# A change to a kernel

A Trainium2 kernel in raw Bass. Each change is traced through the code before it is run; then its result is given, and at the end why.

## The inputs

From the reference program:

~~~python
D_MODEL = 1024
BATCH = 1
SEQ = 512
DEPTH = 1
DEC_BATCH = 8
DEC_SEQ = 8
PAST_LEN = 4096
PAGE_SIZE = 128
H_R = 4
DK_R = 128
DV_R = 256
QK_R = H_R * DK_R
V_R = H_R * DV_R
H_M = 4
DH_M = 256
W_M = H_M * DH_M
CONV_W = 4
N_KEYS = 128
N_EXPERTS = N_KEYS * N_KEYS
P_HEADS = 8
P_DKEY = 256
P_HALF = P_DKEY // 2
P_TOPK = 16
P_BLOCK = 256
CHUNK = 128
ROPE_BASE = 10000.0
EPS = 1e-6
IN_SIZES = (QK_R, QK_R, V_R, V_R, W_M, W_M, W_M, H_M, H_M, D_MODEL, D_MODEL)
IN_WIDTH = 2 * QK_R + 2 * V_R + 3 * W_M + 2 * H_M + 2 * D_MODEL
kernel_name = 'hybrid_retention_mlstm_peer_step'
_drawn_inputs = setup_inputs
def setup_inputs(seed: int = 0) -> dict:
    key = jax.random.key(seed)
    ks = jax.random.split(key, 32)
    f32 = jnp.float32
    def nrm(k, shape, scale):
        return jax.random.normal(k, shape, f32) * scale
    def gain(k, shape):
        return 1.0 + 0.01 * jax.random.normal(k, shape, f32)
    return {
        'x_prompt': nrm(ks[0], (BATCH, SEQ, D_MODEL), 1.0),
        'x_sample': nrm(ks[1], (DEC_BATCH, DEC_SEQ, D_MODEL), 1.0),
        'state_ret': nrm(ks[2], (DEPTH, DEC_BATCH, H_R, DK_R, DV_R), 2.0),
        'state_mlstm_C': nrm(ks[3], (DEPTH, DEC_BATCH, H_M, DH_M, DH_M), 0.5),
        'state_mlstm_n': nrm(ks[4], (DEPTH, DEC_BATCH, H_M, DH_M), 0.5),
        'state_mlstm_m': nrm(ks[5], (DEPTH, DEC_BATCH, H_M), 1.0),
        'state_conv': nrm(ks[6], (DEPTH, DEC_BATCH, CONV_W - 1, W_M), 1.0),
        'norm1_g': gain(ks[7], (DEPTH, D_MODEL)),
        'w_in': nrm(ks[8], (DEPTH, D_MODEL, IN_WIDTH), D_MODEL ** -0.5),
        'b_i': nrm(ks[9], (DEPTH, H_M), 0.1),
        'b_f': 3.0 + nrm(ks[10], (DEPTH, H_M), 0.5),
        'conv_w': nrm(ks[11], (DEPTH, CONV_W, W_M), 0.5),
        'conv_b': nrm(ks[12], (DEPTH, W_M), 0.02),
        'w_mq': nrm(ks[13], (DEPTH, H_M, DH_M, DH_M), DH_M ** -0.5),
        'w_mk': nrm(ks[14], (DEPTH, H_M, DH_M, DH_M), DH_M ** -0.5),
        'ret_norm_g': gain(ks[15], (DEPTH, H_R, DV_R)),
        'mlstm_norm_g': gain(ks[16], (DEPTH, H_M, DH_M)),
        'w_br': nrm(ks[17], (DEPTH, V_R, D_MODEL), V_R ** -0.5),
        'w_bm': nrm(ks[18], (DEPTH, W_M, D_MODEL), W_M ** -0.5),
        'w_out': nrm(ks[19], (DEPTH, D_MODEL, D_MODEL), D_MODEL ** -0.5),
        'norm2_g': gain(ks[20], (DEPTH, D_MODEL)),
        'w_pq': nrm(ks[21], (DEPTH, D_MODEL, P_HEADS * P_DKEY), D_MODEL ** -0.5),
        'sub_keys1': nrm(ks[22], (DEPTH, N_KEYS, P_HALF), P_HALF ** -0.5),
        'sub_keys2': nrm(ks[23], (DEPTH, N_KEYS, P_HALF), P_HALF ** -0.5),
        'expert_u': nrm(ks[24], (DEPTH, N_EXPERTS, D_MODEL), D_MODEL ** -0.5),
        'expert_v': nrm(ks[25], (DEPTH, N_EXPERTS, D_MODEL), P_HEADS ** -0.5),
        'norm_f_g': gain(ks[26], (D_MODEL,)),
    }
def setup_inputs(seed=0):
    import zlib
    import numpy as np
    out = dict(_drawn_inputs(seed))
    spreads = {}
    factors = {'ret_norm_g': 25.065, 'mlstm_norm_g': 28.388, 'norm2_g': 12.685, 'norm_f_g': 31.276}
    for name, (base, spread) in spreads.items():
        noise = np.random.default_rng([zlib.crc32(name.encode()), seed]).standard_normal(out[name].shape)
        drawn = base * np.exp(spread * noise) if base else spread * noise
        out[name] = __import__('jax').numpy.asarray(drawn.astype(out[name].dtype))
    for name, factor in factors.items():
        out[name] = (out[name] * factor).astype(out[name].dtype)
    return out
~~~

## The kernel

This version passes the check below. Parts that the changes do not touch are left out, as marked.

~~~python
import math
import numpy as np
import concourse.bass as bass
from concourse import mybir
from contextlib import ExitStack
F32 = mybir.dt.float32
F32R = mybir.dt.float32r
U32 = mybir.dt.uint32
ACT = mybir.ActivationFunctionType
ALU = mybir.AluOpType
AX = mybir.AxisListType.X
P = 128
D = 1024
KD = D // P
SEQ = 512
NB = 8
# ... lines 17 to 19 left out
NT = NCH + 1
TOK = SEQ + NS
HALF_TOK = TOK // 2
PAST = 4096
H = 4
DK = 128
DV = 256
DH = 256
# ... lines 28 to 38 left out
GRP = 512
# ... lines 40 to 42 left out
C_IF = C_XM + 3 * D
C_GR = C_IF + 2 * H
C_GM = C_GR + D
# ... lines 46 to 48 left out
FIRST, LAST = (0, 1), (2, 3, 4)
FIRST_TOK = len(FIRST) * P
LAST_TOK = TOK - FIRST_TOK
# ... lines 52 to 105 left out
NTAB = _TABLES.shape[1]
COLS = ["norm1_g", "norm2_g", "ret_norm_g", "mlstm_norm_g", "conv_b", "conv_w0", "conv_w1", "conv_w2", "conv_w3"]
class Arena:
    def __init__(self, tensor, words):
        self.tensor, self.words, self.top = tensor, words, 0
# ... lines 111 to 113 left out
    def take(self, *shape, at=None):
        n = int(np.prod(shape))
        if at is None and self.top < self.words < self.top + n:
            self.top = self.words
        a = self.top if at is None else at
        if at is None:
            self.top += n
        if a < self.words:
            assert a + n <= self.words, (a, n, self.words)
            v = self.tensor[:, a:a + n]
        else:
            a -= self.words
            assert a + n <= self.upper_words, (a, n, self.upper_words)
            v = self.upper[:, a:a + n]
        if len(shape) == 1:
            return v
        names = "abcd"[:len(shape)]
        return v.rearrange("p (" + " ".join(names) + ") -> p " + " ".join(names),
                           **{k: s for k, s in zip(names[1:], shape[1:])})
# ... lines 133 to 145 left out
class SplitProducts:
    UK = 2
    U = KD // UK
    def __init__(self, sem, prefix, xs, ws, wf, nf, products, short=None):
        self.short = short
        self.xs, self.ws, self.wf, self.nf, self.products = xs, ws, wf, nf, products
# ... lines 152 to 163 left out
    def load(self, sp, g, u, first, weight):
        if not first or u >= self.nf:
            sp.wait_ge(self.lo, self.U * g + (u + 1 - self.nf))
        sp.dma_start(self.wf[:, u % self.nf], weight[:, u * self.UK:(u + 1) * self.UK, :]).then_inc(self.arrived[u % self.nf], 16)
    def split_hi(self, act, g, u, first, x=None):
# ... lines 169 to 171 left out
        elif not first:
# ... lines 173 to 176 left out
        act.activation(self.ws[:, u % 2, 0], self.wf[:, u % self.nf], ACT.Copy).then_inc(self.hi, 1)
    def split_lo(self, dve, g, u, x=None):
# ... lines 179 to 182 left out
        dve.tensor_tensor(self.ws[:, u % 2, 1], self.wf[:, u % self.nf], self.ws[:, u % 2, 0].bitcast(F32),
                          ALU.subtract).then_inc(self.lo, 1)
    def multiply(self, pe, g, bank, token_major, free, tiles=NT):
        passes = ((0, 0), (0, 1), (1, 0))
        for u in range(self.U):
            pe.wait_ge(self.lo, self.U * g + (u + 1))
            for j in range(tiles if token_major else GRP // P):
# ... lines 190 to 206 left out
def program(nc, I, O):
    with ExitStack() as ctx:
        LOWER = NTAB + len(COLS) * KD + 4 * KD * TOK + NT * H * (DH + 1) + NT * D + NT * 2 * H
        UPPER = 53200 - LOWER
        SPLIT = 2 * KD * TOK + 2 * 2 * SplitProducts.UK * GRP
        A = Arena(ctx.enter_context(nc.sbuf_tensor("lower", [P, LOWER], F32)), LOWER)
        bank = [ctx.enter_context(nc.psum_tensor(f"bank{i}", [P, GRP], F32)) for i in range(8)]
        tab = A.take(NTAB)
        T = {k: tab[:, a:a + n] for k, (a, n) in _WHERE.items()}
        cols = A.take(len(COLS), KD)
        col = {k: cols[:, i, :] for i, k in enumerate(COLS)}
        xnT = A.take(KD, TOK)
        yrT = A.take(KD, TOK)
        BASE = A.top
        held = []
        def sem(name):
            held.append(nc.alloc_semaphore(name=name))
            return held[-1]
        def retire():
            env["finished"] = held[:]
            held.clear()
        def release():
            for s in env["finished"]:
                nc.release_semaphore(s)
        env = dict(nc=nc, I=I, O=O, A=A, bank=bank, T=T, tab=tab, cols=cols, col=col, xnT=xnT, yrT=yrT, sem=sem)
        def plain_upper(stack, name):
            A.set_upper(stack.enter_context(nc.sbuf_tensor(name, [P, UPPER], F32)), UPPER)
        def split_upper(stack, name):
            A.set_upper(stack.enter_context(nc.sbuf_tensor(name, [P, UPPER - SPLIT], F32)), UPPER - SPLIT)
            xs = stack.enter_context(nc.sbuf_tensor(name + "_x_split", [P, 2 * KD * TOK], F32R))
            ws = stack.enter_context(nc.sbuf_tensor(name + "_w_split", [P, 2 * 2 * SplitProducts.UK * GRP], F32R))
            env["xs"] = xs[:, :].rearrange("p (s k t) -> p s k t", s=2, k=KD)
            env["ws"] = ws[:, :].rearrange("p (r s k c) -> p r s k c", r=2, s=2, k=SplitProducts.UK)
        def split_part(stack, name, tokens, uk):
            x_words, w_words = 2 * KD * tokens, 2 * 2 * uk * GRP
            A.set_upper(stack.enter_context(nc.sbuf_tensor(name, [P, UPPER - x_words - w_words], F32)), UPPER - x_words - w_words)
            xs = stack.enter_context(nc.sbuf_tensor(name + "_x_split", [P, x_words], F32R))
            ws = stack.enter_context(nc.sbuf_tensor(name + "_w_split", [P, w_words], F32R))
            env["xs"] = xs[:, :].rearrange("p (s k t) -> p s k t", s=2, k=KD)
            env["ws"] = ws[:, :].rearrange("p (r s k c) -> p r s k c", r=2, s=2, k=uk)
        proj = A.take(NT, 2 * QK_R + 2 * V_R)
        PROJ_END = A.top
        with ExitStack() as upper:
            split_upper(upper, "upper1")
            norm_and_retention_projection(env, proj)
        A.top = PROJ_END
        with ExitStack() as upper:
            plain_upper(upper, "upper2")
            retention(env, proj)
        A.top = BASE
        v = A.take(NT, H, DH + 1)
        o = A.take(NT, D)
        kT = A.take(KD, TOK)
        qT = A.take(KD, TOK)
        gates = A.take(NT, 2 * H)
        assert A.top == LOWER
        with ExitStack() as upper:
            split_upper(upper, "upper3")
            mlstm_projection(env, v, o, kT, qT, gates)
        A.top = LOWER
# ... lines 267 to 272 stand in the diff
        A.top = BASE
        x1 = A.take(NT, D)
        xn2 = A.take(NT, D)
        at_kT, at_qT = BASE + NT * H * (DH + 1) + NT * D, BASE + NT * H * (DH + 1) + NT * D + KD * TOK
        at_xnT, at_yrT = BASE - 2 * KD * TOK, BASE - KD * TOK
        keys = A.take(2, NKEY, at=3 * D)
        flat = lambda t: t.rearrange("p c d -> p (c d)")[:, 0:KD * LAST_TOK].rearrange("p (k t) -> p k t", k=KD)
        yr_last, hm_last = flat(x1[:, len(FIRST):, :]), flat(xn2[:, len(FIRST):, :])
        A.top = LOWER
        with ExitStack() as upper:
            words = split_part(upper, "upper5", FIRST_TOK, 2)
            env["xn2T"] = A.take(KD, FIRST_TOK, at=at_kT)
            env["junk"] = A.take(D, at=at_kT + KD * FIRST_TOK)
            retire()
            early = (A.take(Merge.NF, 1, GRP, at=0), [sem(f"p6m_w_arrived{i}") for i in range(Merge.NF)])
            merge_first(env, hmT, x1, xn2, keys, yr_last, hm_last, early)
            release()
        A.top = LOWER
        with ExitStack() as upper:
            split_part(upper, "upper6", LAST_TOK, 1)
            homes = [None, at_kT + KD * LAST_TOK, at_qT, at_qT + 2 * D, at_yrT, at_yrT + 2 * D, at_xnT, at_xnT + 2 * D]
            env["junk"] = A.take(D, at=2 * D)
            env["kT_low"] = A.take(KD, LAST_TOK, at=at_kT)
            experts(env, x1, xn2, keys, yr_last, hm_last, homes, early)
def transpose_tile(pe, src, ident, banks, n, last_sem, before=None):
    for half in range(2):
        if before:
            before(half)
        for j in range(4):
            k = half * 4 + j
            ins = pe.transpose(banks[half][:, j * P:j * P + n], src[0:n, k * P:(k + 1) * P], ident[0:n, 0:n])
        ins.then_inc(last_sem, 1)
def quarter(b, n):
    return b[:, :].rearrange("p (k t) -> p k t", k=4)[:, :, 0:n]
def norm_and_retention_projection(env, proj):
    nc, I, A, T, bank, sem = (env[k] for k in ("nc", "I", "A", "T", "bank", "sem"))
    xnT, col = env["xnT"], env["col"]
    NF = 4
    wf = A.take(NF, SplitProducts.UK, GRP)
    ms = A.take(NT, 1)
    x, junk = proj[:, :, 0:D], proj[:, 0, D:2 * D]
    NG = proj.shape[2] // GRP
    i0 = _WHERE["ident"][0]
    NALL = (2 * QK_R + V_R) // GRP
    split = SplitProducts(sem, "p1", env["xs"], env["ws"], wf, NF, NT, NALL)
    U = split.U
    tables, ident, loaded = sem("p1_tables"), sem("p1_ident"), [sem(f"p1_x_loaded{c}") for c in range(NT)]
    squares, roots, normed = sem("p1_squares"), sem("p1_roots"), sem("p1_normed")
    turned, kept = sem("p1_turned"), sem("p1_kept")
    copied, own = sem("p1_copied"), sem("p1_own")
    w_in = I["w_in"].rearrange("(k p) c -> p k c", p=P)
    with nc.Block() as block:
        @block.sync
        def _(sp):
            for c in range(NCH):
                sp.dma_start(x[:, c, :], I["x_prompt"][c * P:(c + 1) * P, :]).then_inc(loaded[c], 16)
                if c == 0:
                    sp.dma_start(T["ident"], I["tables"][:, i0:i0 + P]).then_inc(ident, 16)
                    sp.dma_start(env["cols"].rearrange("p a b -> p (a b)"), I["cols"]).then_inc(ident, 16)
            sp.dma_start(x[0:NS, NCH, :], I["x_sample"]).then_inc(loaded[NCH], 16)
            for u in range(U):
                split.load(sp, 0, u, True, w_in[:, :, 0:GRP])
            sp.dma_start(env["tab"][:, 0:i0], I["tables"][:, 0:i0]).then_inc(tables, 16)
            sp.dma_start(env["tab"][:, i0 + P:], I["tables"][:, i0 + P:]).then_inc(tables, 16)
            with sp.Fori(1, NG) as g:
                for u in range(U):
                    split.load(sp, g, u, False, w_in[:, :, bass.ds(g * GRP, GRP)])
            sp.wait_ge(tables, 32)
        @block.scalar
        def _(act):
# ... lines 343 to 350 left out
            def copy_out(g):
                for c in range(len(FIRST) if isinstance(g, int) and g >= NALL else NT):
                    n = rows(c)
                    act.wait_ge(split.steps, split.product_done(g, c))
                    act.activation(proj[0:n, c, bass.ds(g * GRP, GRP)], bank[c][0:n, :], ACT.Copy).then_inc(copied, 1)
# ... lines 356 to 409 left out
def retention(env, proj):
    nc, I, O, A, T, bank, sem = (env[k] for k in ("nc", "I", "O", "A", "T", "bank", "sem"))
    yrT, col = env["yrT"], env["col"]
# ... lines 413 to 417 left out
    S = A.take(H, DV)
# ... lines 419 to 430 left out
    masked, stored = sem("p2_masked"), sem("p2_stored")
# ... lines 432 to 451 left out
    with nc.Block() as block:
        @block.sync
        def _(sp):
            for h in range(H):
                sp.dma_start(SS[:, h], I["state_ret"].rearrange("b h k v -> h k b v")[h]).then_inc(states, 16)
            sp.wait_ge(new_state, NCH * H)
            sp.dma_start(O["ret_p"].rearrange("h k v -> k h v"), S).then_inc(stored, 16)
            for h in range(H):
                sp.wait_ge(new_state, NCH * H + NB * (h + 1))
                sp.dma_start(O["ret_s"].rearrange("b h k v -> h k b v")[h], SS[:, h]).then_inc(stored, 16)
            sp.wait_ge(stored, 16 * (H + 1))
# ... lines 463 to 498 left out
        def _(dve):
# ... lines 500 to 563 left out
            def keep_y(c):
                n = rows(c)
                for half in range(2):
                    dve.wait_ge(yturned, 2 * c + half + 1)
                    k = 4 * half
                    dve.tensor_tensor(yrT[:, k:k + 4, c * P:c * P + n], quarter(bank[7], n),
# ... lines 570 to 666 left out
def mlstm_projection(env, v, o, kT, qT, gates):
    nc, I, O, A, T, bank, sem = (env[k] for k in ("nc", "I", "O", "A", "T", "bank", "sem"))
# ... lines 669 to 673 left out
    NF = 2
    wf = A.take(NF, SplitProducts.UK, GRP)
# ... lines 676 to 688 left out
    products_qk, q_kept, k_kept, stored = (sem("p3_" + n) for n in ("products_qk", "q_kept", "k_kept", "stored"))
    w_in = I["w_in"].rearrange("(k p) c -> p k c", p=P)
    NG = 3 * D // GRP
    XG = D // GRP
    NB4 = GRP // P
    split = SplitProducts(sem, "p3", env["xs"], env["ws"], wf, NF, [NB4] * XG + [NT] * XG + [len(FIRST)] * XG)
# ... lines 695 to 698 left out
    def weight(g):
        return w_in[:, :, C_XM + g * GRP:C_XM + (g + 1) * GRP]
    with nc.Block() as block:
        @block.sync
        def _(sp):
            sp.dma_start(past[0:NB * PAD, :], I["state_conv"]).then_inc(past_read, 16)
            for g in range(NG):
                for u in range(U):
                    split.load(sp, g, u, g == 0, weight(g))
                if g == 0:
                    sp.dma_start(wif, w_in[:, :, C_IF:C_IF + 2 * H]).then_inc(small, 16)
                    sp.dma_start(bias, I["bias"].broadcast_to([P, 2 * H])).then_inc(small, 16)
                    sp.dma_start(wqk[:, 0], I["w_mq"].rearrange("h (k p) e -> p (h k) e", p=P)).then_inc(wqk_in, 16)
                    sp.dma_start(wqk[:, 1], I["w_mk"].rearrange("h (k p) e -> p (h k) e", p=P)).then_inc(wqk_in, 16)
            sp.wait_ge(tail_out, 2)
            sp.dma_start(O["conv_p"], tail_rows[0:PAD, :]).then_inc(stored, 16)
            sp.dma_start(O["conv_s"], tail_rows[PAD:NTAIL, :]).then_inc(stored, 16)
            sp.wait_ge(stored, 32)
        @block.scalar
        def _(act):
# ... lines 719 to 730 left out
            def copy_out(g):
                for c in range(split.products[g]):
# ... lines 733 to 738 left out
                    else:
                        act.activation(o[0:n, c, (g - 2 * XG) * GRP:(g - 2 * XG + 1) * GRP], bank[c][0:n, :], ACT.Sigmoid).then_inc(copied, 1)
# ... lines 741 to 756 left out
        def _(dve):
# ... lines 758 to 795 left out
            for half in range(2):
                dve.wait_ge(tail_turned, half + 1)
                dve.tensor_copy(tail_rows[0:NTAIL, half * GRP:(half + 1) * GRP], bank[5 + half][0:NTAIL, :]).then_inc(tail_out, 1)
# ... lines 799 to 803 left out
        @block.tensor
        def _(pe):
            pe.wait_ge(past_read, 16)
            n = NB * PAD
            for k in range(KD):
                ins = pe.transpose(bank[5][:, k * n:(k + 1) * n], past[0:n, k * P:(k + 1) * P], T["ident"][0:n, 0:n])
            ins.then_inc(past_turned, 1)
            pe.wait_ge(past_in, 1)
            for g in range(NG):
                def free(j, g=g):
                    if 1 <= g < XG:
                        pe.wait_ge(xm_copied, NB4 * (g - 1) + j + 1)
                    elif g == XG:
                        pe.wait_ge(xm_copied, NB4 * (g - 1) + j // 2 + 1)
                    elif g > XG:
                        pe.wait_ge(copied, copies(g - 1) + j + 1)
                split.multiply(pe, g, bank, g >= XG, free, split.products[g])
                if g == XG:
                    pe.wait_ge(xm_copied, KD)
                    pe.wait_ge(small, 32)
                    for c in range(NT):
                        m = rows(c)
                        for k in range(KD):
                            ins = pe.matmul(bank[7][0:m, c * 2 * H:(c + 1) * 2 * H], xnT[:, k, c * P:c * P + m], wif[:, k, :],
                                            start=k == 0, stop=k == KD - 1)
                    ins.then_inc(if_done, 1)
            pe.wait_ge(tail_in, 1)
            for half in range(2):
                for j in range(4):
                    ins = pe.transpose(bank[5 + half][0:NTAIL, j * P:(j + 1) * P], tails[:, half * 4 + j, :], T["ident"])
                ins.then_inc(tail_turned, 1)
            pe.wait_ge(act_out, 1)
            pe.wait_ge(wqk_in, 32)
            pe.wait_ge(if_kept, 1)
            for h in range(H):
                for s, kept in ((0, q_kept), (1, k_kept)):
                    for i in range(2 * EH):
                        e, half = i // 2, i % 2
                        if h:
                            pe.wait_ge(kept, 2 * EH * (h - 1) + i + 1)
                        else:
                            if 4 * s + i < NT:
                                pe.wait_ge(copied, copies(NG))
                            elif 4 * s + i < 7:
                                pe.wait_ge(tail_out, 4 * s + i - 4)
                        for d in range(EH):
                            ins = pe.matmul(bank[4 * s + i][:, 0:HALF_TOK], wqk[:, s, EH * h + d, e * P:(e + 1) * P],
                                            xcT[:, EH * h + d, half * HALF_TOK:(half + 1) * HALF_TOK], start=d == 0, stop=d == EH - 1)
                ins.then_inc(products_qk, 1)
def mlstm(env, v, o, kT, qT, gates):
# ... lines 854 to 859 stand in the diff
    m_last = A.take(2, H)
    top_, mb, u, w_prev, floor_ = A.take(H), A.take(2 * H), A.take(H), A.take(H), A.take(3, H)
    expo, wkd = A.take(2 * H), A.take(2 * H)
    den = A.take(H)
    stats, mv, rstd = A.take(H, 6), A.take(H, 2), A.take(H)
    dA, dM, dW = A.take(H, P), A.take(H, P), A.take(H, P)
# ... lines 866 to 872 stand in the diff
    nT_in, nT_out = A.take(2, NB * H), A.take(2, H + NB * H)
    decm, decB = A.take(NB, H), A.take(NB, H)
    kz = A.take(NB, DH, at=0)
    names = ("small loads0 loads1 stored stored_h0 stored_h1 absolute lf_in lf_done b_done a_done own act_own diagA bcA mx diagM "
             "w_en diagW picked bcM bcW scores kturned expo wkd masked dwT probs qh kw y ycopied kv C_new var root ydone "
             "yturned hm qz kz decm dec_done dec_in n_turned n_in n_out n_out_turned n_out_rows n_col ml "
             "y_s ys_copied kv_s Cs_new").split()
# ... lines 880 to 885 stand in the diff
    sample_y = bank[0][0:NS, P:P + NE]
    def kv_bank(i):
        return bank[4 + i % 4][:, 0:NE]
    def of(c, prompt, sample):
        return sample if c == NCH else prompt
    qTv = qT.rearrange("p (h e) t -> p h e t", h=H)
    with nc.Block() as block:
        @block.gpsimd
        def _(pool):
            for s in env["finished"]:
                pool.sem_clear(s)
        @block.sync
        def _(sp):
            def load(h):
                for e in range(2):
                    sp.dma_start(Cs[:, h % 2, :, e, 0:DH], C_dram[h][:, :, e, :]).then_inc(S[f"loads{h % 2}"], 16)
            sp.dma_start(n_rows[0:NB * H, :], I["state_n"]).then_inc(S["small"], 16)
            for s in range(NB):
                sp.dma_start(m_prev[s * TS:(s + 1) * TS, 1, :], I["state_m"][s:s + 1, :].broadcast_to([TS, H])).then_inc(S["small"], 16)
            load(0)
            load(1)
            for h in range(H):
                for part in range(2):
                    sp.wait_ge(S["Cs_new"], 2 * NB * h + NB * (part + 1))
                    some = slice(part * NB // 2, (part + 1) * NB // 2)
                    for e in range(2):
                        sp.dma_start(C_out[h][:, some, e, :], Cs[:, h % 2, some, e, 0:DH]).then_inc(S[f"stored_h{h % 2}"], 16)
                sp.wait_ge(S["n_col"], h + 1)
# ... lines 914 to 919 stand in the diff
            sp.wait_ge(S["n_out_rows"], 1)
            sp.dma_start(O["n_p"], n_rows[0:H, :]).then_inc(S["stored"], 16)
# ... lines 922 to 930 stand in the diff
            chain = Chain(act, S["act_own"])
            chain.then(act.activation(sp_, z, ACT.Abs))
            chain.then(act.activation(sp_, sp_, ACT.Exp, scale=-1.0))
            act.activation(sp_, sp_, ACT.Ln, bias=1.0).then_inc(S["absolute"], 1)
            def stabiliser_exps(c):
                n = rows(c)
                act.wait_ge(S["mx"], FRONT.index(c) + 1)
                act.activation(w_prev[0:n], u[0:n], ACT.Exp)
                act.activation(floor_[0:n, of(c, c % 2, 2)], mb[0:n, H:2 * H], ACT.Exp, scale=-1.0).then_inc(S["w_en"], 1)
            def weight_exps(c):
                n = rows(c)
                act.wait_ge(S["expo"], FRONT.index(c) + 1)
                act.activation(of(c, wkd, wkd_s)[0:n], expo[0:n], ACT.Exp).then_inc(S["wkd"], 1)
                act.wait_ge(S["masked"], FRONT.index(c) + 1)
                for h in range(H):
                    act.activation(tmp[0:n, h, 0:n], tmp[0:n, h, 0:n], ACT.Exp, bias=a[0:n, c, h:h + 1]).then_inc(S["dwT"], 1)
            def copy_sample_output(h):
                act.wait_ge(S["y_s"], h + 1)
                act.activation(yb_s[0:NS, h], sample_y, ACT.Copy).then_inc(S["ys_copied"], 1)
            def root(c):
                n = rows(c)
                act.wait_ge(S["var"], BACK.index(c) + 1)
                act.activation(rstd[0:n, :], mv[0:n, :, 1], ACT.Sqrt, bias=EPS).then_inc(S["root"], 1)
            for c in (NCH, 0):
                stabiliser_exps(c)
                weight_exps(c)
            copy_sample_output(0)
            for c in range(NCH):
                if c == NCH - 1:
                    root(NCH)
                if c:
                    act.wait_ge(S["ydone"], BACK.index(c - 1) + 1)
                for h in range(H):
                    act.wait_ge(S["y"], H * c + h + 1)
                    act.activation(yb[:, h], bank[6 + h % 2][:, 0:NE], ACT.Copy).then_inc(S["ycopied"], 1)
                if c < NCH - 1:
                    stabiliser_exps(c + 1)
                root(c)
                if c < NCH - 1:
                    weight_exps(c + 1)
                    copy_sample_output(c + 1)
        @block.vector
        def _(dve):
            chain = Chain(dve, S["own"])
            dve.memset(m_prev[:, 0, :], 0.0)
            dve.wait_ge(S["absolute"], 1)
            dve.scalar_tensor_tensor(out=lf, in0=gates[:, :, H:2 * H], scalar=0.0, in1=sp_, op0=ALU.min,
                                     op1=ALU.subtract).then_inc(S["lf_done"], 1)
            dve.wait_ge(S["b_done"], 1)
            dve.tensor_copy(b[:, 0:NCH, :], bank[0][:, 0:NCH * H].rearrange("p (c h) -> p c h", c=NCH))
# ... lines 981 to 1076 left out
            def sample_q(h):
                dve.wait_ge(S[f"loads{h % 2}"], 32 * (h // 2 + 1))
                dve.tensor_copy(Cs[:, h % 2, :, :, DH].rearrange("p b e -> p e b"), n_in_v[:, :, :, h])
# ... lines 1080 to 1089 left out
            def sample_state(h):
                dve.wait_ge(S["y_s"], h + 1)
                for s in range(NB):
                    for e in range(2):
                        dve.wait_ge(S["kv_s"], 2 * NB * h + 2 * s + e + 1)
                        dve.scalar_tensor_tensor(out=Cs[:, h % 2, s, e], in0=Cs[:, h % 2, s, e],
# ... lines 1096 to 1098 left out
                dve.tensor_copy(n_out_v[:, :, :, h], Cs[:, h % 2, :, :, DH].rearrange("p b e -> p e b")).then_inc(S["n_col"], 1)
# ... lines 1100 to 1179 left out
        def _(pe):
# ... lines 1181 to 1235 left out
            def output(c, h):
                out = bank[6 + h % 2][:, 0:NE]
# ... lines 1238 to 1246 left out
            def sample_output(h):
# ... lines 1248 to 1251 left out
                for s in range(NB):
                    for e in range(2):
                        ins = pe.matmul(sample_y, qz[:, e, s], Cs[:, h % 2, s, e], start=False, stop=s == NB - 1 and e == 1)
# ... lines 1255 to 1324 left out
class Merge:
    XG = D // GRP
    NB4 = GRP // P
    NF = 4
    def __init__(self, env, name, tiles, uk, sets, turn_banks, xn, yr, hm, branch, x1, xn2, g_row, lead=None, query=None, early=None):
        I, A, sem = env["I"], env["A"], env["sem"]
        self.tiles, self.UK, self.U, self.turn_banks = tiles, uk, KD // uk, turn_banks
        self.sets, self.operands, self.branch, self.merged, self.query = sets, (xn, yr, hm), branch, branch[0], query
# ... lines 1333 to 1339 left out
        self.x1, self.xn2, self.g_row, self.xn2T, self.junk = x1, xn2, g_row, env["xn2T"], env["junk"]
        self.xs, self.ws, self.ident = env["xs"], env["ws"], env["T"]["ident"]
        self.wf = early[0] if early else A.take(self.NF, uk, GRP)
        self.early = early
# ... lines 1344 to 1348 left out
        w_in = blocks_of(I["w_in"])
        whole = [w_in[:, :, C_GR:C_GR + D], w_in[:, :, C_GM:C_GM + D], blocks_of(I["w_br"]), blocks_of(I["w_bm"]), blocks_of(I["w_out"])]
        w_pq = blocks_of(I["w_pq"])
        queries = [w_pq[:, :, j * GRP:(j + 1) * GRP] for j in range(QG)]
        own_gates = [w_in[:, :, C_QKVG + 2 * QK_R + V_R:C_XM], w_in[:, :, C_XM + 2 * D:C_IF]]
        self.weights = queries[0:self.L]
        self.weights += [own_gates[i // self.XG][:, :, (i % self.XG) * GRP:(i % self.XG + 1) * GRP] for i in range(self.late)]
        self.weights += [whole[g // self.XG][:, :, (g % self.XG) * GRP:(g % self.XG + 1) * GRP] for g in range(5 * self.XG)]
        self.weights += queries[0:self.NG - self.QUERIES]
        self.opened, self.applied = sem(name + "_opened"), sem(name + "_applied")
        self.arrived = early[1] if early else [sem(f"{name}_w_arrived{i}") for i in range(self.NF)]
        (self.hi, self.lo, self.steps, self.xin, self.row, self.sig, self.gated, self.merge, self.own, self.x1_in, self.squares,
         self.roots, self.normed, self.turned, self.xn2T_in, self.kept) = (sem(f"{name}_{n}") for n in (
             "split_hi", "split_lo", "steps", "x", "row", "sigmoids", "gated", "merged", "own", "x1", "squares",
# ... lines 1363 to 1384 left out
    def columns(self, g):
        return FIRST_TOK if g < self.L else self.n
    def load(self, sp, g, u):
        i = self.U * g + u
        if i < self.NF and self.early:
            return
        if i >= self.NF:
            sp.wait_ge(self.lo, i - self.NF + 1)
        sp.dma_start(self.wf[:, u % self.NF], self.weights[g][:, u * self.UK:(u + 1) * self.UK, :]).then_inc(self.arrived[u % self.NF], 16)
    def scalar(self, act):
        m, U, NB4 = self.m, self.U, self.NB4
        def split_hi(g, u):
            act.wait_ge(self.arrived[u % self.NF], 16 * ((U // self.NF) * g + u // self.NF + 1))
# ... lines 1398 to 1405 left out
            act.activation(self.ws[:, u % 2, 0], self.wf[:, u % self.NF], ACT.Copy).then_inc(self.hi, 1)
        def gates(g):
            for j in range(NB4):
                act.wait_ge(self.steps, self.product_done(g, j))
                act.activation(self.branch[(g - self.base) // self.XG][:, (g % self.XG) * NB4 + j, :], self.bank(g, j)[:, 0:self.n],
                               ACT.Sigmoid).then_inc(self.sig, 1)
        def open_gates(g):
            e = g - self.L
            for j in range(NB4):
# ... lines 1415 to 1417 left out
                act.activation(self.branch[0][:, (e % self.XG) * NB4 + j, :], self.bank(g, j)[:, 0:self.n],
                               ACT.Silu if e < self.XG else ACT.Sigmoid).then_inc(self.opened, 1)
        def mean_square(i):
# ... lines 1421 to 1424 left out
            act.activation(self.junk[0:n, :], self.x1[0:n, c, :], ACT.Square, accum_out=self.ms[0:n, c, :]).then_inc(self.squares, 1)
# ... lines 1426 to 1472 left out
    def vector(self, dve):
        m, U, NB4 = self.m, self.U, self.NB4
        chain = Chain(dve, self.own)
        def split_lo(g, u):
# ... lines 1477 to 1482 left out
            dve.tensor_tensor(self.ws[:, u % 2, 1], self.wf[:, u % self.NF], self.ws[:, u % 2, 0].bitcast(F32),
                              ALU.subtract).then_inc(self.lo, 1)
        def times_branch(g):
            which = (g - self.GATES) // self.XG
            for j in range(NB4):
# ... lines 1488 to 1490 left out
                v = self.branch[which][:, k, :]
                dve.tensor_tensor(v, v, self.bank(g, j)[:, 0:self.n], ALU.mult).then_inc(self.gated, 1)
        def apply_gates(g):
            e = g - self.L
            for j in range(NB4):
# ... lines 1496 to 1498 left out
                dve.tensor_tensor(y, y, self.branch[0][:, k, :], ALU.mult).then_inc(self.applied, 1)
        def add_branches(g):
            for j in range(NB4):
                k = (g % self.XG) * NB4 + j
                dve.wait_ge(self.gated, self.XG * NB4 + k + 1)
                dve.tensor_tensor(self.merged[:, k], self.merged[:, k], self.branch[1][:, k], ALU.add).then_inc(self.merge, 1)
        def add_x(g, i):
            c, n = self.tiles[i], rows(self.tiles[i])
            dve.wait_ge(self.steps, self.product_done(g, i))
            x = self.x1[0:n, c, (g % self.XG) * GRP:(g % self.XG + 1) * GRP]
            dve.tensor_tensor(x, x, self.bank(g, i)[0:n, :], ALU.add).then_inc(self.x1_in, 1)
        def normalise(i):
# ... lines 1511 to 1513 left out
            dve.scalar_tensor_tensor(out=self.xn2[0:n, c, :], in0=self.x1[0:n, c, :], scalar=self.ms[0:n, c, :],
                                     in1=self.g_row[0:n, :], op0=ALU.mult, op1=ALU.mult).then_inc(self.normed, 1)
# ... lines 1516 to 1549 left out
    def tensor(self, pe):
# ... lines 1551 to 1567 left out
        def turn(i):
            c = self.tiles[i]
            pe.wait_ge(self.normed, i + 1)
            pe.wait_ge(self.x1_in, m + min(m, 2 * (i + 1)))
            def free_turned(half):
                if i >= 2:
                    pe.wait_ge(self.xn2T_in, 2 * (i - 2) + half + 1)
            transpose_tile(pe, self.xn2[:, c, :], self.ident, self.turn_banks[i % 2], rows(c), self.turned, free_turned)
        def multiply(g, u):
            token_major = self.BRANCHES <= g < self.QUERIES
            pe.wait_ge(self.lo, U * g + u + 1)
            for j in range(self.products(g)):
                if u == 0:
                    free(g, j)
                for kk in range(self.UK):
                    k = u * self.UK + kk
                    for xp, wp in ((0, 0), (0, 1), (1, 0)):
                        flags = dict(start=k == 0 and xp + wp == 0, stop=k == KD - 1 and xp == 1)
                        w = self.ws[:, u % 2, wp, kk]
                        if token_major:
                            n = rows(self.tiles[j])
                            ins = pe.matmul(self.bank(g, j)[0:n, :], self.xs[:, xp, k, j * P:j * P + n], w, **flags)
                        else:
                            n = self.columns(g)
                            ins = pe.matmul(self.bank(g, j)[:, 0:n], w[:, j * P:(j + 1) * P], self.xs[:, xp, k, 0:n], **flags)
                if u == U - 1:
                    ins.then_inc(self.steps, 1)
            if u < U - 1:
                ins.then_inc(self.steps, 1)
        for g in range(self.NG + 1):
            if g == self.BRANCHES:
                yield
            if g == self.QUERIES:
                for s in range(self.norm_steps):
                    if 1 <= s <= m:
                        turn(s - 1)
                    yield
                pe.wait_ge(self.xn2T_in, 2 * m)
            if g == self.NG:
                break
            for u in range(U):
                multiply(g, u)
                yield
class Pace:
    def __init__(self, units):
        self.units, self.done = units, 0
    def until(self, n):
        while self.done < n:
            next(self.units, None)
            self.done += 1
    def all(self):
        for _ in self.units:
            pass
# ... lines 1621 to 1631 stand in the diff
        def _(pool):
            for s in env["finished"]:
                pool.sem_clear(s)
        @block.sync
        def _(sp):
# ... lines 1637 to 1648 stand in the diff
            for u in range(merge.NF):
                sp.dma_start(early[0][:, u], w_pq[:, u:u + 1, 0:GRP]).then_inc(early[1][u], 16)
            sp.wait_ge(moved, 64)
        @block.scalar
        def _(act):
            Pace(merge.scalar(act)).all()
        @block.vector
        def _(dve):
            Pace(merge.vector(dve)).all()
        @block.tensor
        def _(pe):
            Pace(merge.tensor(pe)).all()
def experts(env, x1, xn2, keys, yr_last, hm_last, homes, early):
    nc, I, O, A, T, bank, sem = (env[k] for k in ("nc", "I", "O", "A", "T", "bank", "sem"))
    NDIAG = 4
    AHEAD = 2
    LINKS = 13
    NSLOTS = NGRP * TOPK
    TILE_SLOTS = G_TILE * TOPK
    NROUND = len(FIRST) * G_TILE
    HEAD, BULK_SLOTS, BULK, REST_SLOTS = 8, 192, 160, 82
    table = A.take(NGRP, TOPK)
    gate = A.take(NGRP, TOPK)
    dots, act_, wts = A.take(2, TOPK), A.take(2, TOPK), A.take(2, TOPK)
    QUAD = P // 2
    diag = A.take(NDIAG, QUAD)
    ms = A.take(NT, 1)
    s_left = A.take(2, NKEY)
    vals, picks, picks_f = A.take(2, TOPK), A.take(2, TOPK), A.take(2, TOPK)
    cand, cand_left = A.take(NCAND), A.take(NCAND)
    top_s, top_p = A.take(TOPK), A.take(TOPK)
    at, at_f, found = A.take(2, TOPK), A.take(2, TOPK), A.take(2, TOPK)
    onehot = A.take(2, TOPK, TOPK)
    w, total = A.take(TOPK), A.take(1)
    scores = A.take(NROUND, 2 * NKEY)
    g_row = A.take(D)
    branch = [env["kT_low"], A.take(KD, LAST_TOK)]
    lead_x, env["xn2T"] = env["xn2T"], branch[0]
    junk = env["junk"]
    def query(b):
        return branch[1][:, b, :] if b < PH else branch[0][:, b - PH, :]
    spare = [branch[1].rearrange("p k t -> p (k t)"), junk, g_row]
    def lead_query(b):
        per = [t.shape[1] // FIRST_TOK for t in spare]
        for t, n in zip(spare, per):
            if b < n:
                return t[:, b * FIRST_TOK:(b + 1) * FIRST_TOK]
            b -= n
    scored = sem("p6_scored")
    merge = Merge(env, "p6m", LAST, 1, [bank[2:6]], [bank[2:4], bank[4:6]], env["xnT"][:, :, FIRST_TOK:], yr_last, hm_last,
                  branch, x1, xn2, g_row, lead=(lead_x, lead_query, (scored, NROUND // 2)), query=query, early=early)
# ... lines 1700 to 1721 left out
    own, squares, roots, y_done, stored, doubled = (sem("p6_" + n) for n in ("own", "squares", "roots", "y", "stored", "doubled"))
# ... lines 1723 to 1753 left out
    with nc.Block() as block:
        @block.sync
        def _(sp):
            for g in range(merge.NG):
                for u in range(merge.U):
                    if g == merge.QUERIES and u == merge.NF:
                        sp.wait_ge(merge.normed, len(LAST))
                        sp.dma_start(xn2[NS:P, NCH, :], xn2[0:NS, NCH, :]).then_inc(doubled, 16)
                        sp.dma_start(g_row, I["normf_row"].broadcast_to([P, D])).then_inc(ready, 16)
                    merge.load(sp, g, u)
                if g == merge.base + merge.XG:
                    sp.wait_ge(scored, NROUND // 2)
                    sp.dma_start(g_row, I["norm2_row"].broadcast_to([P, D])).then_inc(merge.row, 16)
                if g == merge.GATES + 1:
                    sp.wait_ge(merge.lo, merge.U * (merge.GATES + 1))
                    for c in LAST:
                        src = I["x_prompt"][c * P:(c + 1) * P, :] if c < NCH else I["x_sample"]
                        sp.dma_start(x1[0:rows(c), c, :], src).then_inc(merge.xin, 16)
            for c in range(NT):
                sp.wait_ge(y_done, c + 1)
                dst = O["y_prompt"][c * P:(c + 1) * P, :] if c < NCH else O["y_sample"]
                sp.dma_start(dst, x1[0:rows(c), c, :]).then_inc(stored, 16)
            sp.wait_ge(doubled, 16)
            sp.wait_ge(stored, 16 * NT)
        @block.gpsimd
        def _(pool):
            numbers = table.bitcast(U32)
            for n in range(NSLOTS):
# ... lines 1782 to 1788 left out
                pool.indirect_dma_start(ring[place(n)], None, I["experts"],
                                        bass.IndirectOffsetOnAxis(numbers[:, g, k:k + 1], 0)).then_inc(arrived[place(n)], 16)
        @block.vector
        def _(dve):
# ... lines 1793 to 1850 left out
            def dot(n):
# ... lines 1852 to 1854 left out
                dve.scalar_tensor_tensor(out=u, in0=u, scalar=1.0, in1=xn2[:, tile_of(g), :], op0=ALU.mult,
                                         op1=ALU.mult, accum_out=dots[:, g % 2, k:k + 1]).then_inc(dotted, 1)
            def add(c):
# ... lines 1858 to 1860 left out
                for i in range(2):
                    for j in range(2):
                        if c < NCH or i == 0:
                            x = x1[i * QUAD:(i + 1) * QUAD, c, j * GRP:(j + 1) * GRP]
                        else:
                            x = x1[0:QUAD, c, j * GRP:(j + 1) * GRP]
                            dve.wait_ge(added, 4 * c + j + 1)
                        dve.tensor_tensor(x, x, sums_of(c)[i][j * QUAD:(j + 1) * QUAD, :], ALU.add).then_inc(added, 1)
            def normalise(c):
# ... lines 1870 to 1873 left out
                dve.scalar_tensor_tensor(out=x1[0:n, c, :], in0=x1[0:n, c, :], scalar=ms[0:n, c, :], in1=g_row[0:n, :],
# ... lines 1875 to 1900 left out
        def _(act):
# ... lines 1902 to 1904 left out
            def norm_root(c):
                n = rows(c)
                act.wait_ge(added, 4 * (c + 1))
                act.activation(junk[0:n, :], x1[0:n, c, :], ACT.Square, accum_out=ms[0:n, c, :]).then_inc(squares, 1)
# ... lines 1909 to 1948 left out
        def _(pe):
# ... lines 1950 to 1967 left out
            for n in range(NSLOTS):
                g, c = n // TOPK, tile_of(n // TOPK)
                first, last = n == TILE_SLOTS * c, n == end_of(c) - 1
# ... lines 1971 to 1982 left out
                if first and c == 1:
                    pe.wait_ge(kept_scores, NROUND // 2)
                if first and c >= 2:
# ... lines 1986 to 1988 left out
                for i in range(2):
                    half = slice(i * QUAD, (i + 1) * QUAD)
                    for j in range(2):
                        ins = pe.matmul(sums_of(c)[i][j * QUAD:(j + 1) * QUAD, :], diag[half, n % NDIAG, :],
                                        ring[place(n)][half, D + j * GRP:D + (j + 1) * GRP], start=first, stop=last)
# ... lines 1994 to 2001 left out
def layout(inputs):
# ... lines 2003 to 2005 left out
    return {
# ... lines 2007 to 2009 left out
        "w_in": a["w_in"][0], "w_mq": a["w_mq"][0], "w_mk": a["w_mk"][0], "w_br": a["w_br"][0], "w_bm": a["w_bm"][0],
# ... lines 2011 to 2017 left out
def kernel(**inputs):
# ... lines 2019 to 2022 left out
    I = {k[3:]: nc.dram_tensor(k, v.shape, mybir.dt.from_np(v.dtype), kind="ExternalInput").ap() for k, v in arrays.items()}
    O = {k: nc.dram_tensor(f"out_{k}", s, F32, kind="ExternalOutput").ap() for k, s in OUTS.items()}
    program(nc, I, O)
    r = _run(nc, [arrays], core_ids=[0])
    return tuple(r.results[0][f"out_{k}"].reshape(s) for k, s in zip(OUTS, SHAPES))
~~~

## The check

Each version is built for the chip and then run in the instruction-level simulator with its race detector on. The run must end, and the outputs must be finite and agree with the reference within bounds. A version can fail by a data race, a semaphore race, a deadlock, NaN or inf, wrong values, a read of memory that it has not written, or a refusal by the build. The simulator fills memory that was never written with NaN and refuses most reads of bytes that still belong to an earlier tile.

## Change 1, to the kernel above

~~~diff
--- before.py
+++ after.py
@@ -267,6 +267,8 @@
         with ExitStack() as upper:
             plain_upper(upper, "upper4")
             retire()
+            env["merge_early"] = (A.take(Merge.NF, 2, GRP), [nc.alloc_semaphore(name=f"p5_w_arrived{i}") for i in range(Merge.NF)])
+            A.top = LOWER
             mlstm(env, v, o, kT, qT, gates)
             release()
         hmT = qT
@@ -854,6 +856,7 @@
     nc, I, O, A, T, bank, sem = (env[k] for k in ("nc", "I", "O", "A", "T", "bank", "sem"))
     col = env["col"]
     NE = DH + 1
+    Cs = A.take(2, NB, 2 * NE).rearrange("p s b (e n) -> p s b e n", e=2)
     lf, a, b = A.take(NT, H), A.take(NT, H), A.take(NT, H)
     sp_ = A.take(NT, H)
     m_prev = A.take(2, H)
@@ -866,7 +869,6 @@
     tmp, prob = A.take(H, P), A.take(H, P)
     qh, kw, yb = A.take(H, 2, P), A.take(H, DH), A.take(H, NE)
     Cp = A.take(H, 2, NE)
-    Cs = A.take(2, NB, 2 * NE).rearrange("p s b (e n) -> p s b e n", e=2)
     qz = A.take(2, NB, NS)
     prob_s, qh_s, kw_s, yb_s, wkd_s = A.take(H, NS), A.take(H, 2, NS), A.take(H, DH), A.take(H, NE), A.take(2 * H)
     n_rows = A.take(DH)
@@ -880,6 +882,7 @@
     S = {x: sem("p4_" + x) for x in names}
     C_dram = I["state_C"].rearrange("b h (e p) v -> h p b e v", p=P)
     C_out = O["C_s"].rearrange("b h (e p) v -> h p b e v", p=P)
+    w_gr = env["I"]["w_in"].rearrange("(k p) c -> p k c", p=P)[:, :, C_GR:C_GR + GRP]
     FRONT = [NCH] + list(range(NCH))
     BACK = list(range(NCH - 1)) + [NCH, NCH - 1]
     assert H == NCH
@@ -914,6 +917,9 @@
                 if h + 2 < H:
                     sp.wait_ge(S[f"stored_h{h % 2}"], 64 * (h // 2 + 1))
                     load(h + 2)
+            sp.wait_ge(S["stored_h0"], 64 * H // 2)
+            for u in range(Merge.NF):
+                sp.dma_start(env["merge_early"][0][:, u], w_gr[:, 2 * u:2 * u + 2, :]).then_inc(env["merge_early"][1][u], 16)
             sp.wait_ge(S["C_new"], NCH * 2 * H)
             for e in range(2):
                 sp.dma_start(O["C_p"].rearrange("h (e p) v -> e p h v", p=P)[e], Cp[:, :, e, 0:DH]).then_inc(S["stored"], 16)
@@ -922,9 +928,9 @@
             sp.dma_start(O["n_s"], n_rows[H:H + NB * H, :]).then_inc(S["stored"], 16)
             sp.dma_start(O["m_p"], m_last[0:1, 0, :]).then_inc(S["stored"], 16)
             sp.dma_start(O["m_s"], m_last[0:NS:TS, 1, :]).then_inc(S["stored"], 16)
-            sp.wait_ge(S["stored"], 16 * 6)
             for i in range(2):
                 sp.wait_ge(S[f"stored_h{i}"], 64 * H // 2)
+            sp.wait_ge(S["stored"], 16 * 6)
         @block.scalar
         def _(act):
             z = gates[:, :, H:2 * H]
@@ -1621,11 +1627,12 @@
 def merge_first(env, hmT, x1, xn2, keys, yr_last, hm_last, early):
     nc, I, A, bank, sem = (env[k] for k in ("nc", "I", "A", "bank", "sem"))
     xnT, yrT = env["xnT"], env["yrT"]
+    wf = A.take(Merge.NF, 2, GRP)
     branch = [A.take(KD, FIRST_TOK), A.take(KD, FIRST_TOK)]
     g_row = A.take(D)
     first = slice(0, FIRST_TOK)
     merge = Merge(env, "p5", FIRST, 2, [bank[0:4], bank[4:8]], [bank[2:4], bank[6:8]], xnT[:, :, first], yrT[:, :, first],
-                  hmT[:, :, first], branch, x1, xn2, g_row)
+                  hmT[:, :, first], branch, x1, xn2, g_row, early=(wf, env["merge_early"][1]))
     moved = sem("p5_moved")
     with nc.Block() as block:
         @block.gpsimd
@@ -1637,12 +1644,15 @@
             for g in range(merge.NG):
                 for u in range(merge.U):
                     merge.load(sp, g, u)
-                if g == 0:
+                if g == 1:
                     for c in FIRST:
                         sp.dma_start(x1[:, c, :], I["x_prompt"][c * P:(c + 1) * P, :]).then_inc(merge.xin, 16)
+                if g == 2:
                     sp.dma_start(g_row, I["norm2_row"].broadcast_to([P, D])).then_inc(merge.row, 16)
                     sp.dma_start(yr_last, yrT[:, :, FIRST_TOK:]).then_inc(moved, 16)
+                if g == 3:
                     sp.dma_start(hm_last, hmT[:, :, FIRST_TOK:]).then_inc(moved, 16)
+                if g == 4:
                     sp.dma_start(keys[:, 0], I["keys1"]).then_inc(moved, 16)
                     sp.dma_start(keys[:, 1], I["keys2"]).then_inc(moved, 16)
             w_pq = I["w_pq"].rearrange("(k p) c -> p k c", p=P)
~~~

### Trace

**Step 1. The hunks.**
- `program`, mlstm part: allocates `merge_early`, a [4, 2, 512] buffer at the start of `upper4`, plus four semaphores `p5_w_arrived0..3`; then `A.top = LOWER`.
- `mlstm`: `Cs` moves from after `Cp` to the first take.
- `mlstm`: defines `w_gr`, columns `C_GR:C_GR + GRP` of `w_in`.
- `mlstm`, sync: waits `stored_h0`, then four DMAs into `merge_early`.
- `mlstm`, sync: the `stored` wait goes after the `stored_h` waits.
- `merge_first`: `wf` is taken first and given to `Merge` as `early`.
- `merge_first`, sync: loads of `x1`, `g_row`, `yr_last`, `hm_last`, `keys` spread over g = 1..4.

**Step 2. Where does the early buffer lie?** `A.top` equals `LOWER` = `self.words`, so `self.top < self.words` is false and a = LOWER, upper offset 0. The size is 4·2·512 = 4096 words. The reset of `A.top` puts `Cs` at the same offset: 2·8·514 = 8224 words, each half 4112. The early buffer is 0..4095, entirely inside `Cs[:, 0]`. The other mlstm buffers only shift, and the total is the same. `kz` uses `at=0`, which is in `lower`.

**Step 3. Does an early DMA overwrite a live `Cs[:, 0]`?** Half 0 serves heads 0 and 2. Each head issues 2 parts × 2 e = 4 stores, 64 counts. After head 0: 64, then `load(2)`. After head 2: 128. The new `sp.wait_ge(S["stored_h0"], 64 * H // 2)` asks for 128, the full sum, so the intermixed per-engine increments cannot satisfy it early. The stores' reads are finished.

Other readers and writers of half 0 at head 2: DVE's `sample_q(2)` writes its `DH` column, the PE's `sample_output(2)` reads `Cs[:, 0]`, and DVE's `sample_state(2)` waits `y_s` ≥ 3 before writing. The stores wait for `Cs_new` up to 2·8·2 + 16 = 48, so both the PE reads and the DVE updates precede them. The `DH` column is read by the copy that increments `n_col`; sync waits `n_col` ≥ 4 by the loop's end. Head 3 uses half 1. The sample-state lines 1096 to 1098 and the q lines 1080 to 1089 are not printed; the printed ones leave no later access to half 0.

**Step 4. Does `Cs` at offset 0 collide with the preceding block?** `load(0)` now writes where `upper3` had its `wf` (2048 words) and what follows. Those weight loads were all consumed by the splits, whose products feed the stored results, and the block's stores are waited (`sp.wait_ge(stored, 32)`) before it ends. The region was reused by other mlstm buffers from the start in any case, with the same block boundary between.

**Step 5. Can the new wait deadlock sync?** All 128 counts come from DMAs already issued. Behind it stands `C_new`, 4·2·4 = 32, incremented by compute that does not wait on `stored` in the printed lines. The final waits are reordered only: six stores, 96, and 128 for each `stored_h`. That closes.

**Step 6. Are the bytes still there at the first read in p5?** `A.top = LOWER` before `split_part`; the intervening takes all pass `at=`, so `wf` in `merge_first` is upper offset 0, 4096 words. `split_part` enters the main upper tensor first, as `plain_upper` does, followed by `_x_split` and `_w_split` beyond it. With scoped allocation after the same `lower`, both uppers begin at one address. `branch` starts at 4096. `Merge` no longer takes its own `wf`, so the sum is the same.

**Step 7. Are the bytes the right weights?** p5 has uk = 2, so U = 4 = NF; `load` returns for i = 0..3, exactly group 0. `self.weights[0]` is `queries` if L > 0, `own_gates` if late > 0, otherwise `whole[0]` = columns from `C_GR`. Lines 1333 to 1339 that set L and late are not printed. With no `lead`, both are zero for p5, so group 0 is `C_GR:C_GR + 512`. The slice `2 * u:2 * u + 2` agrees with `u * UK:(u + 1) * UK`. Destination and source are both [128, 2, 512].

**Step 8. Counts on `p5_w_arrived`.** The split waits 16·(g + 1): 16 at g = 0 from the mlstm DMA, 32 at g = 1 after `load(1, u)`, and so on. That load waits `lo` ≥ u + 1, so the old bytes have been read by both split halves. Does a clear hit these semaphores? They come from `nc.alloc_semaphore` directly, not `held`, so neither list of `finished` contains them. At their allocation nothing has been released, so they are fresh. The cost is four more at the mlstm peak; the four p5 ones merely exist sooner. mlstm's own list is about 63, so the 256 on the core, of which some are reserved, is not visibly near, though the unseen sums cannot be formed.

**Step 9. May a DMA remain in flight across a block?** The four are never waited in mlstm, only by the split in p5. Each has its own semaphore, which the Trainium skill's DMA page gives as the only proof of landing. `merge_first` already sends its `early[0]` DMAs the same way into `experts`, with a final wait on `moved` alone.

**Step 10. The spread loads.** Groups for p5 are gates 0–3, branches 4–7, output 8–9. `x1` is first needed in `add_x` at 8 and `g_row` at normalise, so g = 1 and g = 2 precede them. `load(4, u)` waits for `lo` counts from group 3, which need none of the moved loads. In p6m `merge.row` comes at `base + XG` and xin at `GATES + 1`, so the consumers do not expect them earlier.

Destinations: `x1` and `xn2` cover 10240 words at `BASE`, inside `v` and `o` (5140 + 5120). `hm_last` writes `xn2` tiles 2 on, while `normalise` writes tiles 0 and 1. The sources `yrT` and `hmT` past `FIRST_TOK` are not written in p5's printed lines. `moved` still gets 4 × 16 = 64.

**Step 11. Weighing.** The riskiest access is the weight DMA into `Cs[:, 0]` before mlstm ends. It is closed by the `stored_h0` wait at 128 together with `n_col` ≥ 4, and by 4096 ≤ 4112. What remains open is the unprinted L and late, and the reading through `upper5` of bytes written through `upper4`. Neither shows a fault, so a pass is the forecast.

Verdict before the run: it passes the check (chance of passing: 85 in 100).

### Result

The version read memory that it had not written, or went out of bounds.

~~~text
RuntimeError: Attempt to read data for sbuf tensor upper5 (id: 15) accessed memory that's potentially conflicting with
  - upper4 (line 233, 
~~~

## Trying a fix

The message refuses a read of `upper5` because its bytes conflict with `upper4`; it is cut after line 233, the number in `upper4`'s entry. `mlstm` fills `merge_early` through `upper4`. Then `upper4` closes, and the new `wf = A.take(Merge.NF, 2, GRP)` names the same addresses in `upper5`. `Merge.load` skips group 0, so p5's first split reads 4096 words that nothing wrote through `upper5`. Equal addresses, argued in step 6, do not carry ownership across tensors.

One tensor alive through both parts is a repair here. The printed takes of `mlstm` total 20408 of 24396 - `NTAB` words, so a separate 4096-word buffer fits only if `NTAB` is below 0. `Cs` (8224 words) can be that tensor: p5 puts `wf` and both branches, 8192 words, there. The p6 `early` buffer already lies in `lower`.

~~~diff
--- before.py
+++ after.py
@@ -230,6 +230,8 @@
                 nc.release_semaphore(s)
         env = dict(nc=nc, I=I, O=O, A=A, bank=bank, T=T, tab=tab, cols=cols, col=col, xnT=xnT, yrT=yrT, sem=sem)
-        def plain_upper(stack, name):
-            A.set_upper(stack.enter_context(nc.sbuf_tensor(name, [P, UPPER], F32)), UPPER)
+        SHARED = 2 * NB * 2 * (DH + 1)
+        both = ctx.enter_context(ExitStack())
+        def plain_upper(stack, name, less=0):
+            A.set_upper(stack.enter_context(nc.sbuf_tensor(name, [P, UPPER - less], F32)), UPPER - less)
         def split_upper(stack, name):
             A.set_upper(stack.enter_context(nc.sbuf_tensor(name, [P, UPPER - SPLIT], F32)), UPPER - SPLIT)
@@ -238,7 +240,8 @@
             env["xs"] = xs[:, :].rearrange("p (s k t) -> p s k t", s=2, k=KD)
             env["ws"] = ws[:, :].rearrange("p (r s k c) -> p r s k c", r=2, s=2, k=SplitProducts.UK)
-        def split_part(stack, name, tokens, uk):
+        def split_part(stack, name, tokens, uk, less=0):
             x_words, w_words = 2 * KD * tokens, 2 * 2 * uk * GRP
-            A.set_upper(stack.enter_context(nc.sbuf_tensor(name, [P, UPPER - x_words - w_words], F32)), UPPER - x_words - w_words)
+            room = UPPER - x_words - w_words - less
+            A.set_upper(stack.enter_context(nc.sbuf_tensor(name, [P, room], F32)), room)
             xs = stack.enter_context(nc.sbuf_tensor(name + "_x_split", [P, x_words], F32R))
             ws = stack.enter_context(nc.sbuf_tensor(name + "_w_split", [P, w_words], F32R))
@@ -266,8 +269,8 @@
         A.top = LOWER
         with ExitStack() as upper:
-            plain_upper(upper, "upper4")
+            env["shared"] = Arena(both.enter_context(nc.sbuf_tensor("shared", [P, SHARED], F32)), SHARED)
+            plain_upper(upper, "upper4", SHARED)
             retire()
-            env["merge_early"] = (A.take(Merge.NF, 2, GRP), [nc.alloc_semaphore(name=f"p5_w_arrived{i}") for i in range(Merge.NF)])
-            A.top = LOWER
+            env["merge_early"] = (env["shared"].take(Merge.NF, 2, GRP, at=0), [nc.alloc_semaphore(name=f"p5_w_arrived{i}") for i in range(Merge.NF)])
             mlstm(env, v, o, kT, qT, gates)
             release()
@@ -283,5 +286,5 @@
         A.top = LOWER
         with ExitStack() as upper:
-            words = split_part(upper, "upper5", FIRST_TOK, 2)
+            words = split_part(upper, "upper5", FIRST_TOK, 2, SHARED)
             env["xn2T"] = A.take(KD, FIRST_TOK, at=at_kT)
             env["junk"] = A.take(D, at=at_kT + KD * FIRST_TOK)
@@ -292,4 +295,5 @@
         A.top = LOWER
         with ExitStack() as upper:
+            both.close()
             split_part(upper, "upper6", LAST_TOK, 1)
             homes = [None, at_kT + KD * LAST_TOK, at_qT, at_qT + 2 * D, at_yrT, at_yrT + 2 * D, at_xnT, at_xnT + 2 * D]
@@ -857,5 +861,5 @@
     col = env["col"]
     NE = DH + 1
-    Cs = A.take(2, NB, 2 * NE).rearrange("p s b (e n) -> p s b e n", e=2)
+    Cs = env["shared"].take(2, NB, 2 * NE, at=0).rearrange("p s b (e n) -> p s b e n", e=2)
     lf, a, b = A.take(NT, H), A.take(NT, H), A.take(NT, H)
     sp_ = A.take(NT, H)
@@ -1628,6 +1632,7 @@
     nc, I, A, bank, sem = (env[k] for k in ("nc", "I", "A", "bank", "sem"))
     xnT, yrT = env["xnT"], env["yrT"]
-    wf = A.take(Merge.NF, 2, GRP)
-    branch = [A.take(KD, FIRST_TOK), A.take(KD, FIRST_TOK)]
+    wf = env["merge_early"][0]
+    at_branch = Merge.NF * 2 * GRP
+    branch = [env["shared"].take(KD, FIRST_TOK, at=at_branch + i * KD * FIRST_TOK) for i in range(2)]
     g_row = A.take(D)
     first = slice(0, FIRST_TOK)
~~~

The early weights are now written and read through `shared`, which stays open until `upper6` begins, so no tensor boundary lies between. The total for `mlstm` is unchanged; `upper5` has only 32 words less for the remaining takes, since 8224 replace 8192. The waits on `stored_h0` and `n_col` still precede the overwrite. Open are the unprinted accesses to `Cs`, the unprinted small takes of `Merge`, and whether group 0 starts at `C_GR`. A pass is likely. Chance of passing: 85 in 100.

The patched version passed the check.

The run confirms the cause: with `shared` open across both parts the read is accepted, and no second fault shows; the patched version was not run on a chip. The patch removes the change of tensor between the write and the read, adds no wait and gives up nothing of the change: the prefetch and the spread loads stay. If `upper4` and `upper5` begin at one address, as step 6 argues, the early weights use the same words and the same waits as before, and the patch only quiets the check. The moves of `Cs`, `wf` and `branch` were tested only together.

## Why change 1 failed

The deciding rule is the check's own: most reads of bytes that still belong to an earlier tile are refused, this one among them. Before the change, `load` filled group 0 itself, through the same `upper5` view that the split reads.

A chip holds no tensor names. If the two views begin at one address, the DMAs fill the words that the split reads; each DMA has its own semaphore, and ScalarE waits on it, so the printed lines suggest that only the checker objects. That is not run.

The trace in hindsight. Step 6 asked the right question, "Are the bytes still there at the first read in p5?", but answered only by address: "both uppers begin at one address". Ownership of the bytes was not tested, though the check states that rule. Step 11 named "the reading through `upper5` of bytes written through `upper4`" and dismissed it.

Step 9's parallel with `experts` holds for a DMA in flight across a block, but not for the tensors. The passing prefetch into `experts` uses `A.take(Merge.NF, 1, GRP, at=0)`, which `take` serves from `self.tensor`. That is `lower`, entered on the outer stack and alive to the end, and the same view is handed on as `early`. The new one was written and read through two scoped tensors; the patched version gives it one live tensor and one view too. The two `nc.sbuf_tensor(name, ...)` calls showed this before the run.

Step 8's "about 63" is also wrong: `names` holds 56 entries. Step 4's "whose products feed the stored results" holds only in part: that block stores only `conv_p` and `conv_s`, while groups 4 and 5 feed `o`, which it does not store.

To carry over. When a prefetch crosses from one scoped allocation to the next, check that the tensor written and the tensor read are the same live allocation; equal addresses and a semaphore do not satisfy this checker.
